# A change to a kernel

A Trainium2 kernel in raw Bass. Each change is traced through the code before it is run; then its result is given, and at the end why.

## The inputs

From the reference program:

~~~python
D_MODEL = 1024
BATCH = 1
SEQ = 256
DEPTH = 2
N_MIXERS = 2
N_HEADS = 16
HEAD_DIM = 64
NSA_KV_GROUPS = 4
NSA_Q_PER_GROUP = N_HEADS // NSA_KV_GROUPS
CMP_BLOCK = 32
CMP_STRIDE = 16
CMP_HIDDEN = 256
SEL_BLOCK = 64
SEL_TOPK = 16
SEL_Q_CHUNK = 64
WINDOW = 512
Q_BLOCK = 128
NUM_BUCKETS = 32
MAX_DISTANCE = 128
D_FF = 2816
RMS_EPS = 1e-6
NEG_INF = -1e30
FORCED_SCORE = 1e9
Q_DIM = N_HEADS * HEAD_DIM
KV_DIM = NSA_KV_GROUPS * HEAD_DIM
NSA_IN_DIM = Q_DIM + 6 * KV_DIM + 3 * N_HEADS
FOX_IN_DIM = 3 * Q_DIM + N_HEADS
N_NSA_LAYERS = (DEPTH + 1) // 2
N_FOX_LAYERS = DEPTH // 2
kernel_name = "nsa_fox_macaron_sandwich_hybrid"
_drawn_inputs = setup_inputs
def setup_inputs(seed: int = 0) -> dict:
    key = jax.random.key(seed)
    ks = jax.random.split(key, 16)
    nrm = lambda k, shape, fan_in: jax.random.normal(k, shape, jnp.float32) * (fan_in ** -0.5)
    dh = HEAD_DIM
    return {
        "x": jax.random.normal(ks[0], (BATCH, SEQ, D_MODEL), jnp.float32),
        "norm_g": 1.0 + 0.05 * jax.random.normal(ks[1], (DEPTH, 6, D_MODEL), jnp.float32),
        "ffn_w_gate": nrm(ks[2], (DEPTH, 2, D_MODEL, D_FF), D_MODEL),
        "ffn_w_up": nrm(ks[3], (DEPTH, 2, D_MODEL, D_FF), D_MODEL),
        "ffn_w_down": nrm(ks[4], (DEPTH, 2, D_FF, D_MODEL), D_FF),
        "rel_bias": 0.5 * jax.random.normal(ks[5], (NUM_BUCKETS, N_HEADS), jnp.float32),
        "nsa_w_in": nrm(ks[6], (N_NSA_LAYERS, D_MODEL, NSA_IN_DIM), D_MODEL),
        "nsa_cmp_pe": 0.1 * jax.random.normal(ks[7], (N_NSA_LAYERS, 2, CMP_BLOCK, dh), jnp.float32),
        "nsa_cmp_w1": nrm(ks[8], (N_NSA_LAYERS, 2, CMP_BLOCK * dh, CMP_HIDDEN), CMP_BLOCK * dh),
        "nsa_cmp_b1": 0.01 * jax.random.normal(ks[9], (N_NSA_LAYERS, 2, CMP_HIDDEN), jnp.float32),
        "nsa_cmp_w2": nrm(ks[10], (N_NSA_LAYERS, 2, CMP_HIDDEN, dh), CMP_HIDDEN),
        "nsa_w_out": nrm(ks[11], (N_NSA_LAYERS, Q_DIM, D_MODEL), Q_DIM),
        "fox_w_in": nrm(ks[12], (N_FOX_LAYERS, D_MODEL, FOX_IN_DIM), D_MODEL),
        "fox_b_f": 2.0 + 0.1 * jax.random.normal(ks[13], (N_FOX_LAYERS, N_HEADS), jnp.float32),
        "fox_w_out": nrm(ks[14], (N_FOX_LAYERS, Q_DIM, D_MODEL), Q_DIM),
    }
def setup_inputs(seed=0):
    import zlib
    import numpy as np
    out = dict(_drawn_inputs(seed))
    spreads = {}
    factors = {'nsa_cmp_b1': 6.62, 'fox_b_f': 30.544}
    for name, (base, spread) in spreads.items():
        noise = np.random.default_rng([zlib.crc32(name.encode()), seed]).standard_normal(out[name].shape)
        drawn = base * np.exp(spread * noise) if base else spread * noise
        out[name] = __import__('jax').numpy.asarray(drawn.astype(out[name].dtype))
    for name, factor in factors.items():
        out[name] = (out[name] * factor).astype(out[name].dtype)
    return out
~~~

## The kernel

This version passes the check below. Parts that the changes do not touch are left out, as marked.

~~~python
from contextlib import ExitStack
import numpy as np
import concourse.bass as bass
from concourse import mybir
F32 = mybir.dt.float32
F32R = mybir.dt.float32r
ALU = mybir.AluOpType
ACT = mybir.ActivationFunctionType
AX = mybir.AxisListType
P = 128
D = 1024
S = 256
KT = D // P
TT = S // P
FF = 2816
UC = 256
NCH = FF // UC
H = 16
DH = 64
G = 4
CB, CS = 32, 16
NC = (S - CB) // CS + 1
# ... lines 23 to 27 left out
RING = 4
# ... lines 29 to 81 left out
def trunk(nc, x, norm_g, w_gate, w_up, w_down, rel_bias, nsa_in, cmp_pe, cmp_w1, cmp_b1, cmp_w2,
          nsa_out, fox_in, fox_bf, fox_out, consts, onehots, out, scratch):
    with ExitStack() as ctx:
        def sb(name, shape, dt=F32):
            return ctx.enter_context(nc.sbuf_tensor(name, shape, dt))
# ... lines 87 to 89 left out
        raw = sb("raw", [P, RING, 2048])
        wlo = nc.alloc_sbuf_tensor_at("wlo", [P, RING, 2048], F32R, offset=ring_at)
        whi = sb("whi", [P, RING, 2048], F32R)
        res = sb("res", [P, TT, D])
        xhl = sb("xhl", [P, KT, 2, S], F32R)
        xhi, xlo = xhl[:, :, 0, :], xhl[:, :, 1, :]
# ... lines 96 to 118 left out
        pairsv = pairs[:, :].rearrange("p (g t) -> p g t", g=G)
        probc = pairs[:, :].rearrange("p (t h c) -> p t h c", t=TT, h=H)
        back = pairs[0:NB + 1, 0:SCORES]
# ... lines 122 to 128 stand in the diff
        probT_buf = late[:, 0:4 * SCORES]
        probT = probT_buf.rearrange("p (b a n) -> p b a n", b=2, a=2)
        hidR = late[:, 0:1024].rearrange("p (m g r c) -> p m g r c", m=2, g=G, r=4)
        sc = late[:, 4 * SCORES:4 * SCORES + TT * H * NC].rearrange("p (t h c) -> p t h c", t=TT, h=H)
        hid = late[:, 4 * SCORES + TT * H * NC:4 * SCORES + TT * H * NC + 2 * G * NC].rearrange("p (m n) -> p m n", m=2)
        kcmp = sb("kcmp", [P, G, 2, CS])
        vcmp = sb("vcmp", [P, G, DH])
        w2k = sb("w2k", [P, 2, 2, DH])
# ... lines 137 to 167 left out
        ps = ctx.enter_context(nc.psum_tensor("ps", [P, 8, 512], F32))
        ident = cst[:, C_ID:C_ID + P]
        YB, GB, UB, OB, MB = 0, 4, 5, 6, 7
        PTB, NGB = YB + 2, YB + 2
        HB = MB
        CMB = [YB + 3, MB]
        raw_in = [sem(f"raw_in{i}") for i in range(RING)]
        early_in = [sem(f"early_in{i}") for i in range(5)]
        w_hi, w_lo, unit_done = sem("w_hi"), sem("w_lo"), sem("unit_done")
        res_in = [sem("res0_in"), sem("res1_in")]
        ident_in, part_hi = sem("ident_in"), sem("part_hi")
# ... lines 179 to 183 left out
        first_in, first_lo = [sem("first0_in"), sem("first1_in")], sem("first_lo")
# ... lines 185 to 190 left out
        xT_ready, xhi_ready, xlo_ready = sem("xT_ready"), sem("xhi_ready"), sem("xlo_ready")
# ... lines 192 to 196 left out
        proj_ready = sem("proj_ready")
# ... lines 198 to 201 left out
        kcmp_zero = sem("kcmp_zero")
        flat_ready, hid_mm, hid_ready, hidR_zero, hidR_ready = sem("flat_ready"), sem("hid_mm"), sem("hid_ready"), sem("hidR_zero"), sem("hidR_ready")
        cmp_mm, cmp_ready = sem("cmp_mm"), sem("cmp_ready")
        flat_pad, part_mm, part_ready = sem("flat_pad"), sem("part_mm"), sem("part_ready")
        sc_keys, sc_copied, sc_mm, sc_step, sc_logits, sc_exp = sem("sc_keys"), sem("sc_copied"), sem("sc_mm"), sem("sc_step"), sem("sc_logits"), sem("sc_exp")
        probc_zero, probc_ready, probcT_mm, probcT_ready = sem("probc_zero"), sem("probc_ready"), sem("probcT_mm"), sem("probcT_ready")
        scores_mm, logits_ready, exp_done = sem("scores_mm"), sem("logits_ready"), sem("exp_done")
        rsum_ready, fac_ready, prob_ready = sem("rsum_ready"), sem("fac_ready"), sem("prob_ready")
        probT_mm, probT_ready, heads_mm = sem("probT_mm"), sem("probT_ready"), sem("heads_mm")
# ... lines 211 to 213 left out
        stored = sem("stored")
        STAGE0 = {"nsa": 0, "fox": H}
# ... lines 216 to 222 stand in the diff
            if s == NSUB - 1 and post:
                return 4 * s + 2 + t
# ... lines 225 to 339 left out
        def _(pool):
            def rstd_of(s, post, t):
                scale = 4.0 if post and KINDS[s] == "ffn" else 1.0
                i = norm_index(s, post, t)
                eps = scale * EPS
                if post or s > 0:
                    pool.wait_ge(half_sumsq, i - 1)
                    nc.gpsimd.tensor_scalar(ms_half[:, i:i + 1], ss_half[:, i:i + 1], scale / D, eps, ALU.mult, ALU.add).then_inc(half_mean, 1)
                    pool.wait_ge(half_mean, i - 1)
                    eps = ms_half[:, i:i + 1]
                pool.wait_ge(sumsq, i + 1)
                nc.gpsimd.tensor_scalar(ms[:, i:i + 1], ss[:, i:i + 1], scale / D, eps, ALU.mult, ALU.add).then_inc(mean_ready, 1)
                pool.wait_ge(mean_ready, i + 1)
                nc.gpsimd.tensor_tensor(rstd[:, i:i + 1], ms[:, i:i + 1], half[:, :], ALU.pow).then_inc(rstd_ready, 1)
# ... lines 354 to 367 left out
            def scale_probs(n):
# ... lines 369 to 372 left out
                for a in range(2):
                    for t, (c0, c1) in enumerate(((0, P), (P, SCORES))):
                        p_ = prob[b][:, a, c0:c1]
                        c = H * (1 + n % 2) + 2 * (n // 2) + a
                        g_ = gate[:, t, c:c + 1] if n < H else 1.0
                        last = nc.gpsimd.tensor_scalar(p_, p_, fac[:, b, a, t:t + 1], g_, ALU.mult, ALU.mult)
# ... lines 379 to 386 stand in the diff
            load_gain(0, 1)
            load_gain(1, 0)
            for b in range(4):
                pool.wait_ge(unit_done, 9 + 2 * b)
                pool.dma_start(bias[:, 4 * b:4 * b + 4, :],
                               bass.AP(scratch.tensor, 4 * b * SCORES, [[1, P], [SCORES, 4], [1, S]])).then_inc(bias_in, 16)
            for b in range(4):
                pool.wait_ge(unit_done, 17 + 2 * b)
# ... lines 395 to 398 left out
            def pair_tokens(kv):
                pool.wait_ge(proj_ready, kv + 3)
                if kv:
                    pool.wait_ge(flat_ready, 1)
                for a in range(2):
                    src = kcv[64 * a:64 * a + 64, kv, :, :]
                    pool.dma_start(pairsv[0:64, a:G:2, :], src).then_inc(pairs_in[kv], 16)
                    pool.dma_start(pairsv[64:128, a:G:2, 0:S - 1], src[:, :, 1:S]).then_inc(pairs_in[kv], 16)
            nc.gpsimd.memset(kcmp[:, :, :, :], 0.0).then_inc(kcmp_zero, 1)
            pool.wait_ge(glo_ready, 1)
            nc.gpsimd.memset(flatv[:, :, G * NC:64], 0.0).then_inc(flat_pad, 1)
            pair_tokens(0)
            pair_tokens(1)
            pool.wait_ge(part_mm, 1)
            load_w1(1, 0)
            nc.gpsimd.memset(probT_buf[:, 0:1024], 0.0).then_inc(hidR_zero, 1)
            pool.wait_ge(unit_done, U0[1] + 6)
            load_w1(1, 1)
            pool.wait_ge(flat_ready, 2)
            nc.gpsimd.memset(pairs[:, :], 0.0).then_inc(probc_zero, 1)
            for r in range(2):
                pool.wait_ge(unit_done, U0[1] + 7 + r)
                load_w1(1, 2 + r)
                pool.wait_ge(proj_ready, 7 + r)
                for a in range(2):
                    pool.dma_start(kX[64 * (1 - a):64 * (1 - a) + 64, r, :, :], kN[64 * a:64 * a + 64, r, :, :]).then_inc(kx_in[r], 16)
            for n in range(H):
                scale_probs(n)
            between_sublayers(1)
            for s in range(2, NSUB):
                load_gain(s, 1)
                if s + 1 < NSUB:
                    load_gain(s + 1, 0)
                if KINDS[s] == "fox":
                    pool.wait_ge(cum_ready, 1)
                    pool.dma_start(scratch[:, 0:S], cum[0:H, :]).then_inc(cum_out, 16)
                    pool.wait_ge(cum_out, 16)
                    pool.dma_start(bias[:, :, :], bass.AP(scratch.tensor, 0, [[0, P], [SCORES, H], [1, S]])).then_inc(decay_in, 16)
# ... lines 437 to 440 left out
        def _(act):
# ... lines 442 to 449 left out
            def hi_part(u, b):
                cols = slice(1024 * b, 1024 * b + 1024)
                if u < 2:
                    act.wait_ge(raw_in[u] if b else first_in[u], 16)
                elif b == 0:
                    raw_here(u)
                nc.scalar.activation(whi[:, u % RING, cols], raw_of(u)[:, cols], ACT.Copy).then_inc(w_hi if b else part_hi, 1)
# ... lines 457 to 477 left out
            def split_x(s, t):
                for b in range(2):
                    i = 4 * s + 2 * t + b
                    act.wait_ge(xT_ready, i + 1)
                    src = ps[:, YB + 2 * t + b, :].rearrange("p (k n) -> p k n", k=4)
                    nc.scalar.activation(xhi[:, 4 * b:4 * b + 4, t * P:(t + 1) * P], src, ACT.Copy).then_inc(xhi_ready, 1)
# ... lines 484 to 543 left out
            def exps(kind, n):
                b = n % PB
                act.wait_ge(logits_ready, n + 1)
                for a in range(2):
                    for t, (c0, c1) in enumerate(((0, P), (P, SCORES))):
                        p_ = prob[b][:, a, c0:c1]
# ... lines 550 to 568 stand in the diff
                group_hi(N // 2 - 1)
# ... lines 570 to 572 left out
            square_x(0)
# ... lines 574 to 580 stand in the diff
            for s, kind in enumerate(KINDS):
# ... lines 582 to 584 left out
                else:
                    nproj = 10 if kind == "nsa" else 12
                    def evacuate(k):
                        act.wait_ge(unit_done, u0 + k + 1)
                        bank = bank_of(kind, k)
# ... lines 590 to 604 left out
                    def scores_out(r):
                        act.wait_ge(sc_keys, r + 1)
                        if r:
                            act.wait_ge(sc_mm, 1)
                        nc.scalar.activation(scoresT, ps[:, OB if r else YB + 2, 0:S], ACT.Copy).then_inc(sc_copied, 1)
                    def compressed_exp(r):
                        act.wait_ge(sc_logits, r + 1)
                        v = sc[:, :, 8 * r:8 * r + 8, :]
                        nc.scalar.activation(v, v, ACT.Exp).then_inc(sc_exp, 1)
                    def gelu(kv):
                        act.wait_ge(hid_mm, kv + 1)
# ... lines 616 to 619 left out
                    for k in range(1, nproj - 1 if kind == "nsa" else nproj):
                        evacuate(k - 1)
                        if k > 1:
# ... lines 623 to 628 stand in the diff
                        if kind == "nsa" and k == 5:
# ... lines 630 to 636 left out
                            nc.scalar.activation(fT[:, 3, :], fT[:, 2, :], ACT.Ln, bias=1.0).then_inc(f_ln, 1)
# ... lines 638 to 649 stand in the diff
                    square(s, 1, 0, b)
# ... lines 651 to 669 left out
        def _(dve):
            def lo(u):
                if u < NUNITS:
                    dve.wait_ge(w_hi, u + 1)
                    nc.vector.tensor_tensor(wlo[:, u % RING, :], raw_of(u), whi[:, u % RING, :].bitcast(F32), ALU.subtract).then_inc(w_lo, 1)
# ... lines 675 to 724 left out
            def split_x(s, t):
                for b in range(2):
                    dve.wait_ge(xhi_ready, 4 * s + 2 * t + b + 1)
                    src = ps[:, YB + 2 * t + b, :].rearrange("p (k n) -> p k n", k=4)
                    at = (slice(None), slice(4 * b, 4 * b + 4), slice(t * P, (t + 1) * P))
                    nc.vector.tensor_tensor(xlo[at], src, xhi[at].bitcast(F32), ALU.subtract).then_inc(xlo_ready, 1)
# ... lines 731 to 812 left out
            def factors(kind, n):
# ... lines 814 to 846 stand in the diff
                        if j < G_:
# ... lines 848 to 856 stand in the diff
            nc.vector.memset(ones_row[:, :], 1.0).then_inc(ones_set, 1)
            norm_input(0, 0)
# ... lines 859 to 868 stand in the diff
                    ffn(s)
                else:
                    nproj = 10 if kind == "nsa" else 12
                    def gather(kv):
                        dve.wait_ge(pairs_in[kv], 64)
                        if kv:
                            dve.wait_ge(part_mm, 1)
# ... lines 876 to 881 left out
                    def heads_part(v, r):
                        return v[:, :, 8 * r:8 * r + 8]
# ... lines 884 to 887 left out
                    def compressed_logits(r):
                        dve.wait_ge(sc_mm, r + 1)
                        dve.wait_ge(bias_in, 64)
                        hs = slice(8 * r, 8 * r + 8)
                        s_ = ps[:, OB if r else YB + 2, S:2 * S].rearrange("p (t h c) -> p t h c", t=TT, c=CS)
                        nc.vector.tensor_tensor(sc[:, 0, hs, 0:c1], s_[:, 0, :, 0:c1], bias_at(hs, P + CB - 1, c1, CS), ALU.add)
                        nc.vector.tensor_scalar(sc[:, 0, hs, c1:NC], s_[:, 0, :, c1:NC], NEG, None, ALU.add)
                        nc.vector.tensor_tensor(sc[:, 1, hs, :], s_[:, 1, :, 0:NC], bias_at(hs, CB - 1, NC, CS), ALU.add).then_inc(sc_step, 1)
                    def compressed_max(r):
                        s_ = heads_part(sc, r)
                        dve.wait_ge(sc_step, 5 * r + 1)
# ... lines 899 to 911 stand in the diff
                                                                  gate[:, t, hs], ALU.mult, ALU.mult)
                        last.then_inc(sc_step, 1)
# ... lines 914 to 920 stand in the diff
                            src = hid[:, m, :]
# ... lines 922 to 938 stand in the diff
                        dve.wait_ge(cross_ready, crossed(kind, k))
                        scale = DH ** -0.5 if is_query(kind, k) else 1.0
                        bank, c_ = bank_of(kind, k), cross_sb(kind, k)
                        m_ = main_of(bank)
                        if kind == "nsa":
                            dst = [kcv[:, 0], kcv[:, 1], qT[:, 0:2, :], qT[:, 2:4, :], kN[:, 0], kN[:, 1], qT[:, 4:6, :], qT[:, 6:8, :]][k - 2]
                            nc.vector.scalar_tensor_tensor(dst, m_, scale, c_, ALU.mult, ALU.add).then_inc(proj_ready, 1)
                        else:
                            c = 2 * ((k - 4) // 2)
                            dst = (kF if k % 2 else qT)[:, c:c + 2, :]
                            nc.vector.scalar_tensor_tensor(dst, m_, scale, c_, ALU.mult, ALU.add).then_inc(proj_ready, 1)
# ... lines 950 to 954 left out
                    for k in range(1, nproj - 1 if kind == "nsa" else nproj):
# ... lines 956 to 963 left out
                        if kind == "fox" and k >= 9:
# ... lines 965 to 972 stand in the diff
                            if k == 4:
# ... lines 974 to 977 left out
                            if k == 6:
# ... lines 979 to 991 stand in the diff
                        elif k == 3:
# ... lines 993 to 997 left out
                        elif k in (8, 9, 10):
                            r = 0 if k == 8 else 1
                            hs = slice(KT * r, KT * r + KT)
                            if k < 10:
                                dve.wait_ge(decay_in, 16)
                                masked(near[r], bias[:, hs, 0:P])
                            if k != 9:
# ... lines 1005 to 1016 stand in the diff
                for b in range(2):
# ... lines 1018 to 1034 left out
        def _(pe):
            def mm(out_, l, r, start, stop):
                return nc.tensor.matmul(out_, l, r, start=start, stop=stop)
# ... lines 1038 to 1042 left out
            def wcols(slot):
                return [w[:, slot, :].rearrange("p (k n) -> p k n", k=KT) for w in (whi, wlo)]
# ... lines 1045 to 1056 left out
            def tokens(u, slot, bank, tiles=(0, 1), x_parts=None, before={}):
                pe.wait_ge(w_lo, u + 1)
                wh, wl = wcols(slot)
                for t in tiles:
                    for k in range(KT):
                        if k in before:
                            before[k]()
                        if x_parts is not None and k in (0, 4):
                            pe.wait_ge(xlo_ready, x_parts + 1 + k // 4)
                        last = split_mm(ps[:, bank, t * UC:(t + 1) * UC], (xhi[:, k, t * P:(t + 1) * P], xlo[:, k, t * P:(t + 1) * P]),
                                        (wh[:, k, :], wl[:, k, :]), k == 0, k == KT - 1)
                if TT - 1 in tiles:
                    last.then_inc(unit_done, 1)
            def twin_features(u, bank, between=None):
# ... lines 1071 to 1085 stand in the diff
                tile = slice(t * P, (t + 1) * P)
                n = 0
# ... lines 1088 to 1130 left out
            def first_tokens():
                wh, wl = wcols(0)
                o_ = ps[:, GB, 0:UC]
                def products(v, w, b, signal, count):
                    pe.wait_ge(signal, count)
                    for k in range(4 * b, 4 * b + 4):
# ... lines 1137 to 1146 stand in the diff
                wh, wl = wcols(1)
                o_ = ps[:, UB, 0:UC]
                for b in range(2):
                    pe.wait_ge(w_hi if b else part_hi, 2)
                    for k in range(4 * b, 4 * b + 4):
# ... lines 1152 to 1157 stand in the diff
            def row_products(slot, left, k, t, first=False, final=False):
                wh, wl = wrows(slot)
# ... lines 1160 to 1163 left out
            def rows(u, slot, left, first):
                pe.wait_ge(w_lo, u + 1)
# ... lines 1166 to 1213 left out
            def hold_clock(n):
                for _ in range(n):
                    mm(ps[:, GB, 0:P], ident, ident, True, True)
            def open_sublayer(s, product_T=None):
                u0 = U0[s]
                T1 = [lambda: transpose_input(s, 1, (0,)), lambda: transpose_input(s, 1, (1,))]
                if s == 0:
                    pe.wait_ge(ones_set, 1)
                    pe.wait_ge(gain_row_in, 16)
                    for b in range(2):
                        last = mm(ps[:, OB + b, :], ones_row[:, :], gain_row[:, 512 * b:512 * b + 512], True, True)
                    last.then_inc(gain_mm, 1)
# ... lines 1226 to 1235 stand in the diff
                if KINDS[s] == "fox":
                    tokens_high(u0 + 2, OB, 0, True)
                    pair_low(u0, GB, 0)
# ... lines 1239 to 1301 left out
            def gates(bank, c0, c1):
                pe.wait_ge(glo_ready, 1)
                for k in range(KT):
# ... lines 1305 to 1311 stand in the diff
                    pe.wait_ge(proj_ready, PROJ0["nsa"] + 9)
# ... lines 1313 to 1318 stand in the diff
            def compress_fold(kv):
                pe.wait_ge(part_ready, kv + 1)
                for m in range(2):
                    last = mm(ps[:, CMB[kv], HID + m * 64:HID + m * 64 + G * NC], hid_part[:, m * P:(m + 1) * P], cst[:, C_FOLD:C_FOLD + G * NC], True, True)
                last.then_inc(hid_mm, 1)
            def compress_out(kv):
# ... lines 1325 to 1329 left out
                else:
                    pe.wait_ge(hidR_ready, 1)
                    for g in range(G):
                        for m in range(2):
# ... lines 1334 to 1340 stand in the diff
                    return slice(64 * (h % 2), 64 * (h % 2) + 64)
# ... lines 1342 to 1370 left out
                def turn(g, ready={}):
                    for b in range(3):
# ... lines 1373 to 1381 left out
                        last.then_inc(probT_mm, 1)
                def heads(n):
                    b = n % 2
                    pe.wait_ge(probT_ready, 3 * (n // 2) + 2 + b)
# ... lines 1386 to 1388 left out
                    c0 = (pair % (2 // per)) * S
                    final = kind == "fox" or n % 2 == 1
# ... lines 1391 to 1397 stand in the diff
                        if n in (0, 8):
                            pe.wait_ge(probcT_ready, n // 8 + 1)
                        for a in range(2):
                            compressed_head(a)
                    for a in range(2):
                        mm(ps[side(a), HB, c0:c0 + S], values(n, a, 0), probT[:, b, a, 0:S], kind == "fox", False)
# ... lines 1404 to 1418 stand in the diff
                    elif j == G_:
                        pe.wait_ge(logits_ready, n0 + N)
                        out_rows(0, 0)
# ... lines 1422 to 1431 left out
            for s, kind in enumerate(KINDS):
# ... lines 1433 to 1439 left out
                def project(k, between=None):
                    if kind == "nsa" or k > 4:
                        pe.wait_ge(proj_ready, pr0 + k - 1)
                    if by_token(kind, k):
                        tokens(u0 + k, (u0 + k) % RING, bank_of(kind, k))
                    else:
                        twin_features(u0 + k, bank_of(kind, k), between)
# ... lines 1447 to 1457 left out
                def out_opening(k):
                    u = u0 + nproj + 1
                    if k == 0:
                        pe.wait_ge(olo_ready, PAIR0[kind] + 4)
                        pe.wait_ge(w_lo, u + 1)
                    row_products(u % RING, heads_of(1), k, 0)
                if kind == "nsa":
                    def compressed_scores(r):
                        for pair in range(4 * r, 4 * r + 4):
                            c0 = 32 * (pair - 4 * r)
                            last = mm(ps[c0:c0 + 32, OB if r else YB + 2, 0:S], kcmp[:, 2 * pair // G, :, :].rearrange("p a c -> p (a c)"),
                                      qT[:, pair, :], True, True)
                        last.then_inc(sc_keys, 1)
                    def turn_scores(r):
                        pe.wait_ge(sc_copied, r + 1)
# ... lines 1473 to 1483 stand in the diff
                            for t in range(TT):
                                c0 = (g % 2) * S + t * P
                                last = nc.tensor.transpose(ps[:, OB, c0:c0 + P], probc[:, t, G * g:G * g + G, :].rearrange("p h c -> p (h c)"), ident)
                        last.then_inc(probcT_mm, 1)
                    for k in range(3, 9):
# ... lines 1489 to 1498 left out
                        if k == 6:
                            compress_out(0)
# ... lines 1501 to 1518 stand in the diff
        "nsa_cmp_w1", "nsa_cmp_b1", "nsa_cmp_w2", "nsa_w_out", "fox_w_in", "fox_b_f", "fox_w_out"]
# ... lines 1520 to 1534 left out
~~~

## The check

Each version is built for the chip and then run in the instruction-level simulator with its race detector on. The run must end, and the outputs must be finite and agree with the reference within bounds. A version can fail by a data race, a semaphore race, a deadlock, NaN or inf, wrong values, a read of memory that it has not written, or a refusal by the build. The simulator fills memory that was never written with NaN and refuses most reads of bytes that still belong to an earlier tile. The race detector takes semaphore waits and drains, with what follows from them, as order. Queue order serves between TensorE's matmuls and transposes, except in the row-tile case below; on another engine it does not order a compute instruction's write after an earlier compute instruction's read, whatever the distance. It also counts as data races, when nothing orders them, two engines on one PSUM bank and 32-partition quadrant, reads included; two matmuls from different row tiles of one tiling mode into one bank and quadrant; and two Pool instructions in which different Q7 cores both read or both write the same 16 partitions, the cores being counted from each operand's start partition. A wait on an engine's compute instruction covers its earlier compute instructions. Most reads of SBUF or PSUM bytes last written under another tensor's name are refused, padding included.

## Change 1, to the kernel above

~~~diff
--- before.py
+++ after.py
@@ -122,7 +122,8 @@
         flat = sb("flat", [P, 1024])
         flatv = flat[:, :].rearrange("p (k n) -> p k n", k=16)
         gw = flat[:, 0:KT * GWC].rearrange("p (k n) -> p k n", k=KT)
-        probcT = flat[:, :].rearrange("p (g t) -> p g t", g=G)
+        probcT_first = sb("probcT_first", [P, 2 * S])
+        probcT = [v[:, c:c + S] for v, c in ((probcT_first, 0), (probcT_first, S), (flat, 2 * S), (flat, 3 * S))]
         ghi = sb("ghi", [P, KT, GWC], F32R)
         glo = sb("glo", [P, KT, GWC], F32R)
         late = sb("late", [P, 4 * SCORES + TT * H * NC + 2 * G * NC])
@@ -216,7 +217,6 @@
         PAIR0 = {"nsa": 0, "fox": 8}
         PROJ0 = {"nsa": 0, "fox": 10}
         STAGES = {"nsa": H, "fox": H // 2}
-        EARLY_STAGES = {"nsa": 0, "fox": 3}
         def norm_index(s, post, t):
             if s == 0 and not post:
                 return t
@@ -379,8 +379,11 @@
                 last.then_inc(prob_ready, 1)
             nc.gpsimd.memset(half[:, :], -0.5).then_inc(half_set, 1)
             pool.wait_ge(half_set, 1)
-            for t in range(TT):
-                rstd_of(0, 0, t)
+            rstd_of(0, 0, 0)
+            pool.wait_ge(first_in[1], 16)
+            pool.wait_ge(part_hi, 1)
+            nc.gpsimd.tensor_copy(whi[:, 1, 0:1024], raw[:, 1, 0:1024]).then_inc(part_hi, 1)
+            rstd_of(0, 0, 1)
             pool.wait_ge(pre_evac, 1)
             pool.dma_start(scratch, vec[:, :]).then_inc(vec_out, 16)
             pool.wait_ge(vec_out, 16)
@@ -550,19 +553,17 @@
                         last = nc.scalar.activation(p_, p_, ACT.Exp, bias=nmax[:, b, a, t:t + 1], scale=-1.0,
                                                     accum_out=ssum[:, b, a, t:t + 1])
                 last.then_inc(exp_done, 1)
-            def attend(kind, out_unit, after_exps):
+            def attend(kind, out_unit):
                 n0, p0, N = STAGE0[kind], PAIR0[kind], STAGES[kind]
                 per = 2 if kind == "nsa" else 1
                 def group_hi(g):
                     act.wait_ge(heads_mm, n0 + 2 * g + 2)
                     k, m = 2 * g // per, 2 // per
                     nc.scalar.activation(xhi[:, k:k + m, :], ps[:, HB, 0:m * S].rearrange("p (k n) -> p k n", k=m), ACT.Copy).then_inc(ohi_ready, m)
-                for i in range(EARLY_STAGES[kind], N):
+                for i in range(4, N):
                     if i > 4 and i % 2 == 1:
                         group_hi(i // 2 - 2)
                     exps(kind, n0 + i)
-                    if i in after_exps:
-                        after_exps[i]()
                 hi(out_unit)
                 group_hi(N // 2 - 2)
                 hi(out_unit + 1)
@@ -574,7 +575,6 @@
             for b in range(2):
                 hi_part(0, b)
             split_x(0, 0)
-            hi_part(1, 0)
             square_x(1)
             hi_part(1, 1)
             split_x(0, 1)
@@ -623,6 +623,8 @@
                             hi(u0 + k + 2)
                         if kind == "fox" and k >= 9:
                             exps(kind, H + k - 9)
+                        if kind == "fox" and k == 11:
+                            exps(kind, H + 3)
                         if kind == "nsa" and k == 3:
                             act.wait_ge(gates_mm, 1)
                             nc.scalar.activation(gate_e, ps[0:48, NGB, 0:S], ACT.Exp, scale=-1.0).then_inc(gate_exp, 1)
@@ -638,12 +640,20 @@
                     if kind == "nsa":
                         scores_out(0)
                         evacuate(8)
+                        compressed_exp(0)
+                        exps(kind, 0)
                         hi(u0 + 11)
+                        evacuate(9)
+                        exps(kind, 1)
+                        scores_out(1)
                         part_out(1)
                         gelu(1)
-                        compressed_exp(0)
-                    evacuate(nproj - 1)
-                    attend(kind, u0 + nproj + 2, {5: lambda: scores_out(1), 8: lambda: compressed_exp(1)} if kind == "nsa" else {})
+                        exps(kind, 2)
+                        exps(kind, 3)
+                        compressed_exp(1)
+                    else:
+                        evacuate(nproj - 1)
+                    attend(kind, u0 + nproj + 2)
                     for k in range(2, 3):
                         hi(u0 + nproj + k + 2)
                 for b in range(2):
@@ -814,33 +824,33 @@
                 b = n % PB
                 dve.wait_ge(exp_done, n + 1)
                 nc.vector.reciprocal(fac[:, b], ssum[:, b]).then_inc(fac_ready, 1)
-            def attend(kind, out_unit, after_logits, before_turned={}):
+            def attend(kind, out_unit, after_logits={}, before_turned={}, after_turned={}):
                 n0, p0, N = STAGE0[kind], PAIR0[kind], STAGES[kind]
                 per = 2 if kind == "nsa" else 1
-                def turned_out(g):
-                    for b in range(3):
-                        dve.wait_ge(probT_mm, 3 * g + b + 1)
-                        if g:
-                            dve.wait_ge(heads_mm, 2 * g)
-                        nc.vector.tensor_copy(probT_buf[:, 512 * b:512 * b + 512], ps[:, GB + b, :]).then_inc(probT_ready, 1)
+                def turned_out(g, b):
+                    dve.wait_ge(probT_mm, 3 * g + b + 1)
+                    if g:
+                        dve.wait_ge(heads_mm, 2 * g)
+                    nc.vector.tensor_copy(probT_buf[:, 512 * b:512 * b + 512], ps[:, GB + b, :]).then_inc(probT_ready, 1)
                 def group_lo(g):
                     k, m = 2 * g // per, 2 // per
                     dve.wait_ge(ohi_ready, p0 + k + m)
                     nc.vector.tensor_tensor(xlo[:, k:k + m, :], ps[:, HB, 0:m * S].rearrange("p (k n) -> p k n", k=m), xhi[:, k:k + m, :].bitcast(F32),
                                             ALU.subtract).then_inc(olo_ready, m)
                 G_ = N // 2
-                for i in range(EARLY_STAGES[kind], 4):
-                    logits(kind, n0 + i)
-                    if i in after_logits:
-                        after_logits[i]()
-                    if i:
-                        factors(kind, n0 + i - 1)
                 for j in range(2, G_ + 2):
+                    g = n0 // 2 + j - 2
                     if j in before_turned:
                         before_turned[j]()
-                    turned_out(n0 // 2 + j - 2)
+                    turned_out(g, 0)
+                    if j <= G_:
+                        factors(kind, n0 + 2 * j - 2)
+                    turned_out(g, 1)
                     if j >= 3:
                         group_lo(j - 3)
+                    turned_out(g, 2)
+                    if j in after_turned:
+                        after_turned[j]()
                     if j <= G_:
                         factors(kind, n0 + 2 * j - 1)
                     for i in (2 * j, 2 * j + 1):
@@ -848,9 +858,7 @@
                             logits(kind, n0 + i)
                         if i in after_logits:
                             after_logits[i]()
-                    if j < G_:
-                        factors(kind, n0 + 2 * j)
-                    elif j == G_:
+                    if j == G_:
                         lo(out_unit)
                 lo(out_unit + 1)
                 group_lo(G_ - 1)
@@ -859,10 +867,10 @@
             lo_part(0, 0)
             split_x(0, 0)
             lo_part(0, 1)
+            norm_input(0, 1)
             lo_part(1, 0)
-            norm_input(0, 1)
+            split_x(0, 1)
             lo_part(1, 1)
-            split_x(0, 1)
             for s, kind in enumerate(KINDS):
                 u0 = U0[s]
                 if kind == "ffn":
@@ -899,13 +907,15 @@
                         nc.vector.tensor_reduce(heads_part(cmx, r), s_, AX.X, ALU.max).then_inc(sc_step, 1)
                         dve.wait_ge(sc_step, 5 * r + 2)
                         nc.vector.tensor_tensor(s_, s_, spread(cmx, r), ALU.subtract).then_inc(sc_logits, 1)
-                    def compressed_probs(r):
+                    def compressed_sums(r):
                         s_ = heads_part(sc, r)
-                        hs = slice(8 * r, 8 * r + 8)
                         dve.wait_ge(sc_exp, r + 1)
                         nc.vector.tensor_reduce(heads_part(csum, r), s_, AX.X, ALU.add).then_inc(sc_step, 1)
                         dve.wait_ge(sc_step, 5 * r + 3)
                         nc.vector.reciprocal(heads_part(cfac, r), heads_part(csum, r)).then_inc(sc_step, 1)
+                    def compressed_probs(r):
+                        s_ = heads_part(sc, r)
+                        hs = slice(8 * r, 8 * r + 8)
                         dve.wait_ge(sc_step, 5 * r + 4)
                         for t in range(TT):
                             last = nc.vector.scalar_tensor_tensor(cfac[:, t, hs], cfac[:, t, hs], cst[:, C_VALID + t:C_VALID + t + 1],
@@ -914,7 +924,7 @@
                         dve.wait_ge(sc_step, 5 * r + 5)
                         dve.wait_ge(probc_zero, 1)
                         nc.vector.tensor_tensor(heads_part(probc, r)[:, :, :, 0:NC], s_, spread(cfac, r), ALU.mult).then_inc(probc_ready, 1)
-                    def first_compressed():
+                    def hidden_rows():
                         dve.wait_ge(hid_ready, 2)
                         dve.wait_ge(hidR_zero, 1)
                         for m in range(2):
@@ -922,17 +932,15 @@
                             src = bass.AP(src.tensor, src.offset, [list(src.ap[0]), [NC, G], [0, 4], [1, NC]])
                             last = nc.vector.tensor_copy(hidR[:, m, :, :, 0:NC], src)
                         last.then_inc(hidR_ready, 1)
-                        compressed_probs(0)
-                        join(9)
                     def compressed_values():
                         dve.wait_ge(cmp_mm, 2)
                         nc.vector.tensor_copy(vcmp[:, :, :], ps[:, MB, 0:256].rearrange("p (g d) -> p g d", g=G)).then_inc(cmp_ready, 1)
                     def first_transposed():
                         dve.wait_ge(probcT_mm, 1)
-                        nc.vector.tensor_copy(probcT[:, 0:2, :], ps[:, OB, :].rearrange("p (g n) -> p g n", g=2)).then_inc(probcT_ready, 1)
+                        nc.vector.tensor_copy(probcT_first[:, :], ps[:, OB, :]).then_inc(probcT_ready, 1)
                     def later_transposed():
                         dve.wait_ge(probcT_mm, 2)
-                        nc.vector.tensor_copy(probcT[:, 2:4, :], ps[:, OB, :].rearrange("p (g n) -> p g n", g=2)).then_inc(probcT_ready, 1)
+                        nc.vector.tensor_copy(flat[:, 2 * S:4 * S], ps[:, OB, :]).then_inc(probcT_ready, 1)
                     def join(k):
                         if by_token(kind, k):
                             return
@@ -965,8 +973,17 @@
                             logits(kind, H + k - 9)
                             if k >= 10:
                                 factors(kind, H + k - 10)
+                            if k == 11:
+                                logits(kind, H + 3)
                         if kind == "nsa" and k == 4:
                             gather(0)
+                        if kind == "nsa" and k == 7:
+                            dve.wait_ge(cmp_mm, 1)
+                            dve.wait_ge(kcmp_zero, 1)
+                            for r in range(2):
+                                half_ = slice(64 * r, 64 * r + 64)
+                                last = nc.vector.tensor_copy(kcmp[half_, :, r, 0:NC], ps[half_, CMB[0], 384:384 + G * NC].rearrange("p (g c) -> p g c", g=G))
+                            last.then_inc(cmp_ready, 1)
                         if k > 1:
                             lo(u0 + k + 2)
                         if kind == "nsa":
@@ -979,13 +996,6 @@
                                 dve.wait_ge(gateT_mm, 1)
                                 nc.vector.tensor_copy(gate[:, :, :], ps[:, NGB, S:S + 96].rearrange("p (t n) -> p t n", t=TT)).then_inc(gate_ready, 1)
                                 gather(1)
-                            if k == 7:
-                                dve.wait_ge(cmp_mm, 1)
-                                dve.wait_ge(kcmp_zero, 1)
-                                for r in range(2):
-                                    half_ = slice(64 * r, 64 * r + 64)
-                                    last = nc.vector.tensor_copy(kcmp[half_, :, r, 0:NC], ps[half_, CMB[0], 384:384 + G * NC].rearrange("p (g c) -> p g c", g=G))
-                                last.then_inc(cmp_ready, 1)
                             if k == 8:
                                 compressed_logits(0)
                                 compressed_max(0)
@@ -1005,12 +1015,25 @@
                                 masked(bias[:, hs, P:S], bias[:, hs, P:S])
                     if kind == "nsa":
                         join(8)
-                        attend(kind, u0 + nproj + 2, {0: lambda: lo(u0 + 11), 1: first_compressed, 2: compressed_values, 3: first_transposed,
-                                                      8: lambda: compressed_max(1), 11: lambda: compressed_probs(1)},
-                               {4: lambda: compressed_logits(1), 6: later_transposed})
+                        logits(kind, 0)
+                        compressed_sums(0)
+                        compressed_probs(0)
+                        factors(kind, 0)
+                        logits(kind, 1)
+                        first_transposed()
+                        join(9)
+                        lo(u0 + 11)
+                        factors(kind, 1)
+                        logits(kind, 2)
+                        compressed_logits(1)
+                        compressed_max(1)
+                        hidden_rows()
+                        logits(kind, 3)
+                        attend(kind, u0 + nproj + 2, {7: lambda: compressed_sums(1), 9: lambda: compressed_probs(1)},
+                               {6: later_transposed}, {2: compressed_values})
                     else:
                         join(nproj - 1)
-                        attend(kind, u0 + nproj + 2, {})
+                        attend(kind, u0 + nproj + 2)
                 if s + 1 < NSUB:
                     u = U0[s + 1]
                     lo_half(u, 0)
@@ -1071,15 +1094,14 @@
                 pe.wait_ge(w_hi, u + 1)
                 wh, wl = wcols(u % RING)
                 for a in range(2):
-                    if a == 1 and between:
-                        between()
-                    cols = slice(a * P, (a + 1) * P)
                     for k in range(KT):
-                        mm(ps[:, bank + a, 0:2 * S], wh[:, k, cols], xhl[:, k, :, :].rearrange("p b n -> p (b n)"), k == 0, False)
-                    if a == 0:
-                        pe.wait_ge(w_lo, u + 1)
+                        mm(ps[:, bank + a, 0:2 * S], wh[:, k, a * P:(a + 1) * P], xhl[:, k, :, :].rearrange("p b n -> p (b n)"), k == 0, False)
+                if between:
+                    between()
+                pe.wait_ge(w_lo, u + 1)
+                for a in range(2):
                     for k in range(KT):
-                        last = mm(ps[:, bank + a, 0:S], wl[:, k, cols], xhi[:, k, :], False, k == KT - 1)
+                        last = mm(ps[:, bank + a, 0:S], wl[:, k, a * P:(a + 1) * P], xhi[:, k, :], False, k == KT - 1)
                 last.then_inc(unit_done, 1)
             def twin_high(u, bank, t, before={}):
                 wh = wcols(u % RING)[0]
@@ -1137,10 +1159,10 @@
                         mm(o_, v[:, k, 0:P], w[:, k, :], v is xhi and w is wh and k == 0, v is xhi and w is wl and k == KT - 1)
                 pe.wait_ge(part_hi, 1)
                 products(xhi, wh, 0, xhi_ready, 1)
+                products(xhi, wl, 0, first_lo, 1)
+                products(xlo, wh, 0, xlo_ready, 1)
                 pe.wait_ge(w_hi, 1)
                 products(xhi, wh, 1, xhi_ready, 2)
-                products(xhi, wl, 0, first_lo, 1)
-                products(xlo, wh, 0, xlo_ready, 1)
                 products(xlo, wh, 1, xlo_ready, 2)
                 products(xhi, wl, 1, w_lo, 1)
             def second_tokens():
@@ -1152,6 +1174,18 @@
                         for v in (xhi, xlo):
                             mm(o_, v[:, k, 0:P], wh[:, k, :], k == 0 and v is xhi, False)
                 transpose_input(0, 1)
+                (gh, gl), g_ = wcols(0), ps[:, GB, UC:2 * UC]
+                for b in range(2):
+                    pe.wait_ge(xhi_ready, 3 + b)
+                    for k in range(4 * b, 4 * b + 4):
+                        mm(g_, xhi[:, k, P:2 * P], gh[:, k, :], k == 0, False)
+                for k in range(KT):
+                    mm(g_, xhi[:, k, P:2 * P], gl[:, k, :], False, False)
+                for b in range(2):
+                    pe.wait_ge(xlo_ready, 3 + b)
+                    for k in range(4 * b, 4 * b + 4):
+                        last = mm(g_, xlo[:, k, P:2 * P], gh[:, k, :], False, k == KT - 1)
+                last.then_inc(unit_done, 1)
                 pe.wait_ge(w_lo, 2)
                 for k in range(KT):
                     mm(o_, xhi[:, k, 0:P], wl[:, k, :], False, k == KT - 1)
@@ -1226,10 +1260,8 @@
                     pe.wait_ge(ident_in, 16)
                     hold_clock(2)
                     transpose_input(s, 0)
-                    hold_clock(3)
                     first_tokens()
                     second_tokens()
-                    tokens(u0, u0 % RING, GB, (1,), 4 * s + 2)
                     tokens(u0 + 1, (u0 + 1) % RING, UB, (1,))
                     return
                 pair_high(u0, GB, 0, 4 * s)
@@ -1305,7 +1337,7 @@
                     last = split_mm(ps[0:c1 - c0, bank, 0:S], (ghi[:, k, c0:c1], glo[:, k, c0:c1]), (xhi[:, k, :], xlo[:, k, :]),
                                     k == 0, k == KT - 1)
                 last.then_inc(gates_mm, 1)
-            def compress_hidden(kv):
+            def compress_hidden(kv, between=None):
                 pe.wait_ge(flat_ready, kv + 1)
                 pe.wait_ge(w1_in[kv], 64)
                 if kv:
@@ -1313,6 +1345,8 @@
                 else:
                     pe.wait_ge(flat_pad, 1)
                 for k in range(16):
+                    if between and k == 8:
+                        between()
                     half_ = slice(64 * (k % 2), 64 * (k % 2) + 64)
                     last = mm(ps[half_, CMB[kv], 0:HID], flatv[:, k, :], w1[:, k, :], k < 2, k >= 14)
                 last.then_inc(part_mm, 1)
@@ -1334,7 +1368,7 @@
                             last = mm(ps[:, MB, g * DH:(g + 1) * DH], hidR[:, m, g, :, :].rearrange("p r c -> p (r c)"),
                                       w2v[:, m, :], m == 0, m == 1)
                 last.then_inc(cmp_mm, 1)
-            def attend(kind, after_scores, after_heads, out_rows, out_opening, free, project=None, nproj=0):
+            def attend(kind, opening, after_turn, after_heads, out_rows, out_opening, free):
                 n0, p0, N = STAGE0[kind], PAIR0[kind], STAGES[kind]
                 per = 2 if kind == "nsa" else 1
                 def side(h):
@@ -1391,7 +1425,7 @@
                     compressed = kind == "nsa" and n % 2 == 0
                     def compressed_head(a):
                         g, r = n // G, 32 * ((n - n % 2 + a) % G)
-                        mm(ps[side(a), HB, c0:c0 + S], vcmp[r:r + 32, g, :], probcT[r:r + 32, g, :], True, False)
+                        mm(ps[side(a), HB, c0:c0 + S], vcmp[r:r + 32, g, :], probcT[g][r:r + 32, :], True, False)
                     if compressed:
                         if n == 0:
                             pe.wait_ge(cmp_ready, 2)
@@ -1404,15 +1438,12 @@
                     for a in range(2):
                         last = mm(ps[side(a), HB, c0 + P:c0 + S], values(n, a, 1), probT[:, b, a, S:SCORES], False, final)
                     last.then_inc(heads_mm, 1)
-                for i in range(4):
-                    scores(n0 + i)
-                    if i < EARLY_STAGES[kind]:
-                        project(nproj - EARLY_STAGES[kind] + i)
-                    if i in after_scores:
-                        after_scores[i]()
+                opening(scores)
                 G_ = N // 2
                 for j in range(2, G_ + 2):
                     turn(n0 // 2 + j - 2, free.get(j, {}))
+                    if j in after_turn:
+                        after_turn[j]()
                     if j < G_:
                         for i in (2 * j, 2 * j + 1):
                             scores(n0 + i)
@@ -1473,11 +1504,6 @@
                         for t in range(TT):
                             last = nc.tensor.transpose(ps[:, OB if r else YB + 2, S + t * P:S + (t + 1) * P], scoresT[:, t * P:(t + 1) * P], ident)
                         last.then_inc(sc_mm, 1)
-                    def last_projection():
-                        project(9, lambda: compress_fold(1))
-                    def second_compressed():
-                        pe.wait_ge(proj_ready, pr0 + 10)
-                        compressed_scores(1)
                     def compressed_T(r):
                         pe.wait_ge(probc_ready, r + 1)
                         for g in (2 * r, 2 * r + 1):
@@ -1501,18 +1527,36 @@
                         if k == 7:
                             pe.wait_ge(cmp_ready, 1)
                             compressed_scores(0)
-                    attend(kind, {0: lambda: compress_hidden(1), 1: last_projection, 2: lambda: compress_out(1), 3: lambda: compressed_T(0)},
-                           {2: second_compressed, 3: lambda: turn_scores(1), 5: lambda: compressed_T(1)}, out_rows, out_opening,
-                           {2: {0: lambda: pe.wait_ge(proj_ready, pr0 + nproj), 2: lambda: pe.wait_ge(probcT_ready, 1)},
-                            3: {2: lambda: pe.wait_ge(sc_copied, 2)}, 4: {2: lambda: pe.wait_ge(sc_step, 6)},
-                            6: {2: lambda: pe.wait_ge(probcT_ready, 2)}})
+                    def opening(scores):
+                        def second_stage():
+                            scores(1)
+                            compressed_T(0)
+                        def second_keys():
+                            pe.wait_ge(proj_ready, pr0 + 10)
+                            pe.wait_ge(probcT_ready, 1)
+                            compressed_scores(1)
+                        scores(0)
+                        project(9, second_stage)
+                        compress_hidden(1, second_keys)
+                        scores(2)
+                        compress_fold(1)
+                        turn_scores(1)
+                        scores(3)
+                    attend(kind, opening, {2: lambda: compress_out(1)}, {5: lambda: compressed_T(1)}, out_rows, out_opening,
+                           {2: {2: lambda: pe.wait_ge(sc_step, 6)}, 6: {2: lambda: pe.wait_ge(probcT_ready, 2)}})
                 else:
                     for k in range(3, nproj - 3):
                         if k >= 4:
                             project(k)
                         if k == 3:
                             gates(YB, 48, GWC)
-                    attend(kind, {}, {}, out_rows, out_opening, {2: {b: lambda b=b: pe.wait_ge(proj_ready, pr0 + nproj - 1 + b // 2) for b in (0, 2)}}, project, nproj)
+                    def opening(scores):
+                        for i in range(4):
+                            scores(H + i)
+                            if i != 2:
+                                project(9 + (i + 1) // 2)
+                    attend(kind, opening, {}, {}, out_rows, out_opening,
+                           {2: {b: lambda b=b: pe.wait_ge(proj_ready, pr0 + nproj - 1 + b // 2) for b in (0, 2)}})
                 close_sublayer(u0 + nproj + 1, [heads_of(k) for k in range(1, 4)],
                                lambda i: pe.wait_ge(olo_ready, PAIR0[kind] + 2 * i + 4), next_T(s), 1)
 _INS = ["x", "norm_g", "ffn_w_gate", "ffn_w_up", "ffn_w_down", "rel_bias", "nsa_w_in", "nsa_cmp_pe",
~~~

### Trace

1. Hunks in order.
 - probcT: `probcT_first` [P, 512] is new and holds groups 0 and 1; groups 2 and 3 stay in `flat` 512:1024.
 - `EARLY_STAGES` is removed.
 - Pool: copies `whi[:, 1, 0:1024]` and increments `part_hi`; `rstd_of(0, 0, 1)` comes after it.
 - ACT: `attend` starts at stage 4; `hi_part(1, 0)` is gone; fox gains `exps(H + 3)`; the nsa opening is written out.
 - DVE: `turned_out(g, b)` is split and interleaved with factors; the order of `norm_input` and `lo_part` changes; `compressed_sums` and `hidden_rows` are split off; the kcmp copy is earlier; the nsa opening is written out.
 - PE: `twin_features` does both high passes, then `between`, then both low passes; `first_tokens` is reordered; GB tile 1 moves into `second_tokens`; `compress_hidden` takes a `between`; `attend` takes `opening` and `after_turn`; `compress_out(1)` moves after `turn(0)`; the `free` waits change.

2. Can `part_hi` be met by different increments? ACT's `hi_part(0, 0)` gives 1. Pool waits for 1, then gives 2. ACT's next `part_hi` increment comes after `split_x(0, 1)`, which waits `xT_ready` 3 and 4. PE produces those in `transpose_input(0, 1)`, after its own wait for `part_hi` 2. The third increment therefore follows the second. The Pool copy waits `first_in[1]` 16 for its source and writes an SBUF operand, which Pool may do. `lo_part(1, 0)` then overwrites raw slot 1 in place; its wait is in lines left out.

3. Does the start-up order hang? DVE `norm_input(0, 1)` needs rstd 2, which needs `square_x(1)`. ACT reaches that after `split_x(0, 0)`, fed by the first norm. PE `first_tokens` needs `first_lo` 1, `xlo_ready` 2 and `w_lo` 1, all issued by DVE before `norm_input(0, 1)`. DVE `split_x(0, 1)` now precedes `lo_part(1, 1)`. PE transposes tile 1 before it waits `w_lo` 2, so the chain ends.

4. Does the new GB group damage another? `g_` covers GB 256:512 and starts at k = 0. Its start clears bits over the whole bank, but GB 0:256 finished with `products(xhi, wl, 1, ...)`. The unfinished `o_` is in UB. In `first_tokens` the starting matmul is still xhi·wh at k = 0 and the stopping one xhi·wl at k = 7. These sums hold.

5. `sc_step` counts: r = 0 gives 1 logits, 2 max, 3 sum, 4 reciprocal, 5 factor. `compressed_logits(1)` gives 6 and max gives 7. Later `compressed_sums(1)` gives 8 and 9, matching the waits on 8 and 9. The order by value is kept.

6. nsa opening, followed across engines.
 - PE issues `scores(0)`, the high pass of project 9, `scores(1)`, then `compressed_T(0)` waiting `probc_ready` 1.
 - DVE gives that after join(8), logits(0) and `sc_exp` 1; ACT gives `sc_exp` after evacuate(8).
 - PE finishes project 9; ACT evacuates it after exps(0) and `hi(u0+11)`; DVE runs join(9).
 - `second_keys` waits `proj_ready` 10 and `probcT_ready` 1, both then reachable.
 - ACT `scores_out(1)` and `part_out(1)` follow; PE runs scores(2), fold(1), `turn_scores(1)` and scores(3).
 - DVE `compressed_logits(1)` gets `sc_mm` 2, and `hidden_rows` gets `hid_ready` 2 from gelu(1).
 No cycle appears in the printed lines.

7. Bank 2: `compressed_logits(0)` reads `ps[:, YB + 2, S:2S]`. Formerly `scores(1)` stood after `compress_hidden(1)`, which waits `proj_ready` 9, given by join(8) after that read. Now `scores(1)` comes ahead of it, after only `proj_ready` 8 in `project(9)`. Whether scores(1) uses bank 2 and has its own wait lies in lines 1342 to 1370, left out. This stays open.

8. Turn banks for g = 0: b = 0 and 1 write GB and UB. The removed `proj_ready` 10 wait is replaced by the one in `second_keys`. b = 2 writes OB and waits `sc_step` 6, the read by `compressed_logits(1)`. That covers OB.

9. Moved read: `compress_out(1)`. Its branch waits `hidR_ready` 1 and multiplies `hidR[:, m, g, :, :]` for g 0..3 and m 0..1. Where is hidR? `hidR = late[:, 0:1024]`, and `probT_buf = late[:, 0:4 * SCORES]`, so they are the same bytes. With m=2, g=4, r=4 and c=32, m = 0 fills columns 0:512 and m = 1 fills 512:1024. Who next writes there? DVE `turned_out(0, 0)` copies to `probT_buf[:, 0:512]`, and `turned_out(0, 1)` to 512:1024.

10. Which wait holds DVE back? For g = 0, `turned_out` waits only `probT_mm` 1, 2 and 3 in turn; `if g:` skips the `heads_mm` wait. DVE `before_turned` holds only key 6, and factors(2) waits `exp_done`, not PE's compression. The `cmp_mm` 2 wait is in `compressed_values`, placed in `after_turned` at j = 2, behind all three copies. On PE, `turn(0)` issues b = 0, 1, 2 with `last.then_inc(probT_mm, 1)` each, and only then `after_turn[2]` runs `compress_out(1)`. So `probT_mm` 1 is signalled before any hidR matmul is issued, and 3 also precedes them. Formerly `compress_out(1)` stood ahead of `turn(0)`, so the wait on `probT_mm` covered its reads.

11. Could `hidR_ready` order it the other way? That orders `hidden_rows` before the matmuls, not the matmuls before the later copies on DVE. The first copy can even finish while PE transposes b = 1. PE's read of `late` 0:1024 and DVE's write of those columns are unordered, and the values read would be probabilities instead of hidden rows. PE has no semaphore wait on `probT_ready` ahead of `compress_out(1)` either.

12. Remaining places. probcT: `compressed_head` uses `probcT[g][r:r+32, :]`; groups 0 and 1 are written by `first_transposed`, 2 and 3 by `later_transposed` to `flat` 512:1024, under the names read. Fox: scores 0, project 9, scores 1, project 10, scores 2, scores 3, project 11; the indices from `9 + (i + 1) // 2` are 9, 10 and 11, and DVE does logits(H + 3) at k = 11 before join(11), matching.

13. Weighing: the start-up moves and semaphore counts close; bank 2 is possible but hidden. The hidR overlap rests mainly on printed lines and holds on every schedule, since no path joins PE's `compress_out(1)` to DVE's first two probT copies. Wrong values would follow from it, but the detector meets the unordered SBUF accesses first. Forecast: a data race on `late` between `compress_out(1)` and `turned_out(0, b)`.

Verdict before the run: it fails with a data race (chance of passing: 5 in 100).

### Result

The version failed with a data race.

~~~text
RaceCondition: Single-core race (core 0)
WRITE(late) without proper synchronization with prior op WRITE(late) which is DVE instruction #178, but this WRITE is only synchronized with DVE instructions through #176.
Prior Instruction I-2274 : DVE TensorCopy wait:S[hidR_zero]>=1 out=[dt.float32@late_set:[[2136, 128], [32, 16], [1, 15]]] in=[dt.float32@late_set+2016:[[2136, 128], [15, 4], [0, 4], [1, 15]]] 
Current Instruction I-2283 : DVE TensorCopy wait:S[probT_mm]>=1 out=[dt.float32@late_set:[[2136, 128], [1, 512]]] in=[dt.float32@ps_set+2048:[[4096, 128], [1, 512]]]  update:S[probT_ready]++1
  Fi
~~~

## Trying a fix

Steps 9 to 11 found its cause. I-2274 is the last `hidR` copy of `hidden_rows`, I-2283 is `turned_out(0, 0)` on the same columns of `late`. A repair must put `compress_out(1)`, with its `hidR_ready` wait, ahead of `turn(0)`; then `probT_mm` covers both write and read.

~~~diff
--- before.py
+++ after.py
@@ -1543,5 +1543,6 @@
                         turn_scores(1)
                         scores(3)
-                    attend(kind, opening, {2: lambda: compress_out(1)}, {5: lambda: compressed_T(1)}, out_rows, out_opening,
+                        compress_out(1)
+                    attend(kind, opening, {}, {5: lambda: compressed_T(1)}, out_rows, out_opening,
                            {2: {2: lambda: pe.wait_ge(sc_step, 6)}, 6: {2: lambda: pe.wait_ge(probcT_ready, 2)}})
                 else:
~~~

The wait on `probT_mm` 1 now follows the PE's wait on `hidR_ready` 1 and all its `hidR` reads, so the copies into `late` are ordered. No cycle arises: `hidden_rows` needs only `gelu(1)` and `scores_out(1)`, whose PE work stands earlier. Bank MB is untouched by `turn(0)`, and `compressed_values` keeps its place. The remaining risk is a later fault that this race hid, in the attention stages or the fox opening. Chance of passing: 77 in 100.

The patched version passed the check.

The run confirms the cure in the simulator; the patched version was not run on a chip. It puts only `compress_out(1)` back ahead of `turn(0)`, giving up the place that the change gave it, and `after_turn` is now empty for both kinds.

"The last `hidR` copy" is false: the source offset 2016 makes I-2274 the m = 0 copy. "Needs only `gelu(1)` and `scores_out(1)`" is false too: `hidden_rows` also waits `hidR_zero` 1. "A repair must put `compress_out(1)`" ahead of `turn(0)` is too strict: a DVE wait for `cmp_mm` 2 ahead of `turned_out(0, 0)` would also order the copies behind the `hidR` writes and reads, with `compress_out(1)` left behind `turn(0)` (not run).

## Why change 1 failed

The deciding rule is the check's: semaphore waits and drains order accesses, DVE queue order does not. Before the change the PE waited `hidR_ready` ahead of `turn`, so `probT_mm` carried the `hidR` writes as well as the reads.

A chip could be harmed, depending on timing (not run): nothing holds DVE's copies behind PE's hidR reads, and the Trainium skill's big-picture page calls unsynced access by independent engines a real hazard. Whether the DVE write pair alone would misorder there is not settled.

The trace in hindsight. Steps 9 and 10 decided it.

Step 13 is false on the pair: "a data race on `late` between `compress_out(1)` and `turned_out(0, b)`". The reported pair is `hidden_rows` against `turned_out(0, 0)`, two DVE writes. Step 11 looked only at PE's reads and missed that `hidR_ready`, waited after `turn`, no longer reached the copies. Both hazards have one cause, and the PE pair stands in the code, though no message names it.

Step 7 rested on left-out lines. The patched version keeps that order, so the check found no race there; this settles nothing about the chip. The start-up and `sc_step` doubts of steps 2 to 5 are likewise clear in the simulator.

To carry over. When a wait-carrying consumer moves past the instruction whose signal releases the next writer of aliased bytes, recheck both the old reads and the old writes against that writer, same-engine writes included.
